# A change to a kernel

A Trainium2 kernel in Tile. Each change is traced through the code before it is run; then its result is given, and at the end why.

## The inputs

From the reference program:

~~~python
D_MODEL = 1024
BATCH = 1
SEQ = 256
DEPTH = 2
GRID_W = 64
CTX_LEN = 256
MIX_HALF = D_MODEL // 2
RET_HEADS = 4
RET_DV = MIX_HALF // RET_HEADS
RET_DK = RET_DV // 2
RET_DECAY_BASE = 5
GLA_HEADS = 4
GLA_DV = MIX_HALF // GLA_HEADS
GLA_DK = GLA_DV // 2
GLA_GATE_RANK = 16
GLA_GATE_TAU = 16.0
SCAN_CHUNK = 64
RET_QK = RET_HEADS * RET_DK
RET_V = RET_HEADS * RET_DV
GLA_QK = GLA_HEADS * GLA_DK
GLA_V = GLA_HEADS * GLA_DV
EVEN_SPLITS = (RET_QK, RET_QK, RET_V, RET_V, GLA_QK, GLA_QK, GLA_V, GLA_V, 2 * GLA_GATE_RANK)
EVEN_PROJ = 2 * RET_QK + 2 * RET_V + 2 * GLA_QK + 2 * GLA_V + 2 * GLA_GATE_RANK
ATT_HEAD_DIM = 64
ATT_Q_HEADS = D_MODEL // ATT_HEAD_DIM
ATT_GROUP = 4
ATT_KV_HEADS = ATT_Q_HEADS // ATT_GROUP
WINDOW = 128
ATT_BLOCK = 128
ATT_QW = ATT_Q_HEADS * ATT_HEAD_DIM
ATT_KVW = ATT_KV_HEADS * ATT_HEAD_DIM
ATT_PROJ = ATT_QW + 2 * ATT_KVW
ROPE_BASE = 10000.0
D_FF = 4 * D_MODEL
DEEPNORM_ALPHA = (2.0 * DEPTH) ** 0.25
LN_EPS = 1e-5
RMS_EPS = 1e-6
def setup_inputs(seed=0):
    out = dict(first_inputs(seed))
    for name, value in second_inputs(seed + 1).items():
        if name != "x":
            out[name + "_2"] = value
    return out
def setup_inputs(seed=0):
    import zlib
    import numpy as np
    out = dict(_drawn_inputs(seed))
    spreads = {}
    factors = {'ev_gla_gk_b': 8.0,
     'ev_gla_norm_g': 8.0,
     'od_sink': 8.0,
     'norm1_g_2': 4.004,
     'norm2_g_2': 7.382,
     'lb_logits_2': 7.178,
     'rec_out_g_2': 8.0,
     'q_norm_g_2': 8.0,
     'k_norm_g_2': 8.0,
     'idx_k_norm_g_2': 6.263,
     'idx_k_norm_b_2': 7.14,
     'attn_out_g_2': 8.0,
     'b_rg_2': 8.0,
     'b_re_2': 28.753}
    for name, (base, spread) in spreads.items():
        noise = np.random.default_rng([zlib.crc32(name.encode()), seed]).standard_normal(out[name].shape)
        drawn = base * np.exp(spread * noise) if base else spread * noise
        out[name] = __import__('jax').numpy.asarray(drawn.astype(out[name].dtype))
    for name, factor in factors.items():
        out[name] = (out[name] * factor).astype(out[name].dtype)
    return out
~~~

## The kernel

This version passes the check below. Parts that the changes do not touch are left out, as marked.

~~~python
import math
from contextlib import ExitStack
import numpy as np
import concourse.bass as bass
import concourse.tile as tile
from concourse import mybir
F32 = mybir.dt.float32
F32R = mybir.dt.float32r
BF = mybir.dt.bfloat16
I32 = mybir.dt.int32
AF = mybir.ActivationFunctionType
OP = mybir.AluOpType
AX = mybir.AxisListType
PS = bass.MemoryType.PSUM
# ... lines 15 to 21 stand in the diff
    f = np.float32
    c = {}
    c["ident"] = np.eye(128)
    le = (i[:, None] <= i[None, :]).astype(f)
    ge = (i[:, None] >= i[None, :]).astype(f)
    c["gla_f"] = np.concatenate([le - le[:, 63:64], le, 1 - le], 1) / 16
# ... lines 28 to 38 left out
    pos = np.where(d[:, None] < 32, (tok // 64)[None, :], (tok % 64)[None, :]).astype(f)
    ang = (pos * inv[d % 16][:, None]).astype(f)
# ... lines 41 to 43 left out
    pm = np.zeros((128, 128), f)
# ... lines 45 to 54 left out
    for h in (64, 32, 16, 8, 4, 2, 1):
        base = (i // (2 * h)) * 2 * h
        last = base + h - 1
        second = i > last
        a = i[:, None]
        m_ = np.where(second[None, :], (a > last[None, :]) & (a <= i[None, :]), (a > i[None, :]) & (a <= last[None, :]))
        lev.append(m_)
        msk.append((base[:, None] == base[None, :]) & ~second[:, None] & second[None, :])
    msk.append(np.eye(128))
# ... lines 64 to 66 left out
    adm = np.where(ch[None, :] <= ch[:, None], 0, NEG)
# ... lines 68 to 71 left out
    bk = np.where(r > 0, 16, 0) + np.where(n < 8, n, big)
    oh = np.zeros((128, 384), f)
    oh[bk, np.arange(384)] = 1
    c["buck"] = oh
    c["anti"] = np.eye(128)[::-1]
    c["lt"] = (i[:, None] < i[None, :]).astype(f)
    c["slot"] = np.broadcast_to(i[None, :], (128, 128))
    c["tie"] = np.broadcast_to(np.tile(4.0 - np.arange(4), 8)[None, :], (128, 32))
# ... lines 80 to 87 stand in the diff
    mc[5] = u
    mcb = np.broadcast_to(mc.reshape(1, 96 + 32)[:, :96], (128, 96))
    own = np.stack([(i[:, None] < np.array(PAIR_H)[None, :]), (i[:, None] >= np.array(PAIR_H)[None, :])], 2)
    c["moe"] = np.concatenate([mcb, own.reshape(128, 16).astype(f)], 1)
    return {k: np.ascontiguousarray(v, dtype=f) for k, v in c.items()}
CONSTS = shape_constants()
COFF = {}
_o = 0
for _k, _v in CONSTS.items():
    COFF[_k] = (_o, _v.shape[1])
    _o += _v.shape[1]
NCONST = _o
def const_array():
    return np.concatenate([CONSTS[k] for k in COFF], axis=1)
def emit(tc, I, out, taps=None, stop=None):
# ... lines 103 to 105 left out
    def nm(p):
        cnt[0] += 1
        return f"{p}{cnt[0]}"
    pe, ve, ac, po, sy = nc.tensor, nc.vector, nc.scalar, nc.gpsimd, nc.sync
    cp = st.enter_context(tc.tile_pool(name="const", bufs=1))
    wr = st.enter_context(tc.tile_pool(name="wraw", bufs=5))
    wh = st.enter_context(tc.tile_pool(name="whi", bufs=4))
    wl = st.enter_context(tc.tile_pool(name="wlo", bufs=4))
# ... lines 114 to 119 left out
    def pst(tag, shape=(128, 512)):
        return psum["pool"].tile(list(shape), F32, name=nm(tag + "_"), tag=tag, bufs=psum["tags"][tag])
    dp = st.enter_context(tc.tile_pool(name="dram", bufs=1, space=DR))
    ap_ = st.enter_context(tc.tile_pool(name="act", bufs=1))
    def tap(name, ap):
        if taps and name in taps:
            sy.dma_start(taps[name], ap)
# ... lines 127 to 137 left out
    def mt(tag, shape=(128, 512), dt=F32):
        pool, bufs, _ = misc[tag]
        return pool.tile(list(shape), dt, name=nm(tag + "_"), tag=tag, bufs=bufs)
    def t2(dt=F32, shape=(128, 512)):
        return mt("t2", shape, dt)
# ... lines 143 to 148 left out
    misc_tags(0, t2=8, ro=4, md=6, e2=3, t1=8)
    def t4(dt=F32, shape=(128, 1024)):
        return ap_.tile(list(shape), dt, name=nm("t4_"), tag="b4", bufs=NB["b4"])
    def sm(shape=(128, 16), dt=F32):
        return ap_.tile(list(shape), dt, name=nm("sm_"), tag="sm", bufs=NB["sm"])
    def mmps(shape=(128, 512)):
        return pst("g", shape)
    def xps(shape=(128, 512)):
        return pst("x", shape)
    psum_tags(g=4, x=4)
    CT = {}
    def cload(names, eng=None):
        for n in names:
            o, w = COFF[n]
            CT[n] = cp.tile([128, w], F32, name="c_" + n)
# ... lines 164 to 191 left out
    def rsqrt(o, i, eps, scale=None):
# ... lines 193 to 197 left out
    def act(o, i, fn, **k):
        return ac.activation(o, i, fn, **k)
    def split(src, hi, lo, heng=None, leng=None):
# ... lines 201 to 205 left out
    def wload(src):
        k, f = src.shape[1], src.shape[2]
        r = wr.tile([128, 2048], F32, name=nm("wr_"), tag="wr")
        v = r[:, :k * f].rearrange("p (k f) -> p k f", k=k)
        sy.dma_start(v, src)
        return v
    def wsplit(v, pairs=False, lengs=(None,), own=None):
        nk, f = v.shape[1], v.shape[2]
        per = min(nk, 1024 // f)
        o = []
        for p in range(0, nk, per):
            h = own() if own else wh.tile([128, 1024], F32R, name=nm("wh_"), tag="wh")
            l = own() if own else wl.tile([128, 1024], F32R, name=nm("wl_"), tag="wl")
            h, l = [x_[:, :per * f].rearrange("p (k f) -> p k f", k=per) for x_ in (h, l)]
            src = v[:, p:p + per]
            if pairs:
                for a in range(2):
                    split(src.rearrange("p k (a i d) -> p a k i d", a=2, i=4)[:, a],
                          h.rearrange("p k (i a d) -> p a k i d", a=2, i=4)[:, a],
                          l.rearrange("p k (i a d) -> p a k i d", a=2, i=4)[:, a])
            else:
                split(src, h, l, leng=lengs[p // per % len(lengs)])
            o += [(h[:, j], l[:, j]) for j in range(per)]
        return o
    def h4(dt=F32R):
        return ap_.tile([128, 1024], dt, name=nm("h4_"), tag="b4", bufs=NB["b4"])
    class Opnd:
        def __init__(self, ntok, nk=8):
# ... lines 234 to 243 left out
        def span(self, k, nk, c0, c1):
            g, j = divmod(k, self.per)
            return self._v(self.hi[g])[:, j:j + nk, c0:c1], self._v(self.lo[g])[:, j:j + nk, c0:c1]
        def __getitem__(self, k):
            return self.pair(k)
    def kview(w2d, k0, nk, c0, ncol):
        return w2d[k0 * 128:(k0 + nk) * 128, c0:c0 + ncol].rearrange("(k p) f -> p k f", p=128)
    HF = (slice(0, 512), slice(512, 1024))
    def c128(c):
        return slice(c * 128, (c + 1) * 128)
    def mm3(ps, ah, al, bh, bl, start, stop):
        pe.matmul(ps, ah, bh, start=start, stop=False)
        pe.matmul(ps, ah, bl, start=False, stop=False)
        pe.matmul(ps, al, bh, start=False, stop=stop)
    def gemm_f(w2d, c0, ncol, aT, ntok, evac, pairs=False, mid=None):
        nm_ = ncol // 128
        ps = [mmps((128, ntok)) for _ in range(nm_)]
        for half in range(2):
# ... lines 262 to 273 left out
    def mm_t(ps, aT, tsl, k, w, start, stop, cs=slice(None)):
# ... lines 275 to 279 left out
        ps = {t: mmps((128, ncol)) for t in toks}
        for half in range(2):
# ... lines 282 to 289 left out
    act(csil, crow, AF.Exp, scale=-1.0)
    ve.tensor_scalar(csil, csil, 1.0, None, op0=OP.add)
# ... lines 292 to 302 left out
    MOD = [(I["w_mod"][0], cT1, I["b_mod"][0], 2), (I["w_mod"][1], cT1, I["b_mod"][1], 2),
# ... lines 304 to 311 left out
    def mods_ev(i, blk, ps_of=xps):
        w2d, cT, _, _ = MOD[i]
        ev = biases.pop((i, blk), None) or bias_in(i, blk)
        ps = ps_of((128, 128))
        for half in range(2):
# ... lines 317 to 331 left out
    def mods_steps(blocks):
        def one_k(S, k):
            i, blk, n = S["of"]
            w2d, cT, _, _ = MOD[i]
# ... lines 336 to 345 left out
        def sum_up(S):
            i, blk, n = S["of"]
            ps = xps((128, 128))
            for a in range(4):
                for r in range(n):
                    pe.matmul(ps[32 * a:32 * a + 32, :], oneh[:, r], S["s"][r][:, c128(a)], start=r == 0, stop=r == n - 1,
                              skip_group_check=True, tile_position=(0, 32 * a))
# ... lines 353 to 355 left out
        def turn(S):
            i, blk, n = S["of"]
            if blk not in (4, 5, 10, 11):
                mods_col(i, blk, S["ev"])
        P = Q = None
        for i, blk in blocks:
            S = {"of": (i, blk, 2 if i == 0 or (i == 1 and blk < 4) else 1)}
# ... lines 363 to 391 left out
        hi, lo = dst.span(k, nk, c0, c0 + n)
        split(hv, hi, lo, heng=ve)
    def transpose_in(srcs, dst, c0, sc, bi, ks=range(0, 8, 2)):
# ... lines 395 to 406 left out
    W = I["ev_w_in"][0]
# ... lines 408 to 413 left out
        w2d, cT, b, _ = MOD[0]
        ev, ps = md(), xps((128, 128))
# ... lines 416 to 418 left out
        for half in range(2):
            w = wr.tile([128, 4, 512], F32, name=nm("wr_"), tag="wr")
# ... lines 421 to 468 left out
    act(u, ex, AF.Identity, scale=-1.0, bias=one)
    act(lg, u, AF.Ln)
    ve.tensor_scalar(mk, u, 1.0, None, op0=OP.is_equal)
# ... lines 472 to 511 left out
        sq = t2()
        po.tensor_tensor(sq, o, o, op=OP.mult)
        ss = sm((128, 4))
# ... lines 515 to 527 left out
        ps = xps()
        for a in range(4):
            pe.transpose(ps[:, c128(a)], y[:, c128(a)], ident)
        hi, lo = yT[kchunk]
# ... lines 532 to 553 left out
    ps = xps()
# ... lines 555 to 579 left out
    gemm_f(W, 1536, 512, hT, 512, ev_f(qb, kb, 0.125, 1.0), mid=low_gates)
# ... lines 581 to 651 left out
    for h_, (o, ss) in enumerate(heads):
# ... lines 653 to 660 left out
    dec, att = {}, {}
    def ret_decay(head):
        lf, lb = lg[:, head:head + 1], lg[:, 4 + head:5 + head]
        D = t4()
# ... lines 665 to 689 left out
        att[head] = Ax, Ac
# ... lines 691 to 699 left out
    for h_, (o, ss) in enumerate(heads):
# ... lines 701 to 707 left out
    ps = xps((128, 64))
# ... lines 709 to 711 left out
    def sc_bias(i, j, cs, cb, name, nrow=2):
        s_ = cp.tile([128, nrow, 8], F32, name=name + "s")
        b_ = cp.tile([128, nrow, 8], F32, name=name + "b")
# ... lines 715 to 721 left out
    def brow1024(src_ap, eng=None):
        t_ = t4()
        (eng or po).dma_start(t_, bass.AP(tensor=src_ap.tensor, offset=src_ap.offset, ap=[[0, 128], [1, 1024]]))
# ... lines 725 to 735 left out
        po.tensor_tensor(z, z, rows[0], op=OP.mult)
        po.tensor_tensor(z, z, rows[1], op=OP.add)
# ... lines 738 to 747 left out
        for _ in range(n):
# ... lines 749 to 768 left out
    ps = {t: mmps() for t in (2, 3, 0, 1)}
    for half in (1, 0):
# ... lines 771 to 778 left out
    for half in (1, 0):
        for k, x_ in enumerate(wsplit(wload(kview(Wo, half * 4, 4, 512, 512)))):
# ... lines 781 to 799 left out
        hi, lo = hid[j]
        split(s, hi, lo)
    W1, W2 = I["mlp_w1"][0], I["mlp_w2"][0]
# ... lines 803 to 811 left out
        ps = mmps()
# ... lines 813 to 817 left out
    ps = [mmps() for _ in range(4)]
# ... lines 819 to 903 left out
    po.dma_start(sinkr, bass.AP(tensor=I["od_sink"].tensor, offset=I["od_sink"].offset, ap=[[0, 128], [1, 16]]))
    nsink = cp.tile([128, 16], F32, name="nsink")
    for cb in range(2):
        ve.tensor_scalar(nsink[:, cb * 8:cb * 8 + 8].rearrange("p (m h) -> p m h", h=2),
                         sinkr[:, cb * 8:cb * 8 + 8].rearrange("p (h m) -> p m h", h=2), -1.0, None, op0=OP.mult)
    W = I["od_w_qkv"][0]
    def rope(raw, dst):
        ps = xps((128, 256))
        pe.matmul(ps, CT["perm"], raw, start=True, stop=True)
        tmp = t1()
# ... lines 914 to 943 left out
    for cb in range(2):
        def ev_q(m, ps, cb=cb):
# ... lines 946 to 955 left out
    T_ = [dict() for _ in pairs]
    def a_scores(i):
        cb, tq, m = pairs[i]
        s_ = T_[i]["s"] = pst("s", (128, 2, 512))
        qs = slice(m * 256 + tq * 128, m * 256 + tq * 128 + 128)
        ks = slice(cb * 512, cb * 512 + 512)
# ... lines 962 to 969 left out
        cb, tq, m = pairs[i]
# ... lines 971 to 976 left out
        s_, nmx = T_[i]["s"], T_[i]["nmx"]
        e, den = t4(), sm((128, 4))
# ... lines 979 to 996 left out
        cb, tq, m = pairs[i]
# ... lines 998 to 1036 left out
    W = I["od_w_out"][0]
    def od_out(cb, half):
        r = wr.tile([128, 2048], F32, name=nm("wr_"), tag="wr")
# ... lines 1040 to 1049 left out
    for cb in range(2):
# ... lines 1051 to 1064 left out
    W1, W2 = I["mlp_w1"][1], I["mlp_w2"][1]
# ... lines 1066 to 1086 left out
            sB2 = cp.tile([128, 8], F32, name="sB2")
# ... lines 1088 to 1129 left out
        for hf in range(2):
# ... lines 1131 to 1134 left out
        ss = sm((128, 1))
# ... lines 1136 to 1139 left out
    def x2_chain(a):
        zz, w_ = x2[a], t4()
        tmp = [e2(), e2()] if a == 0 else [xsq[:, hf] for hf in HF]
        bs, mv = sm((128, 2, 6)), sm((128, 2))
        for hf in range(2):
# ... lines 1145 to 1150 left out
        ss = rms_rows(zz, w_ if a else xsq)
# ... lines 1152 to 1160 left out
    W = I["w_in_2"][0]
# ... lines 1162 to 1185 left out
    def ev_qk(dst, cc):
        def f(t, ps):
            sq = t2()
            act(sq, ps, AF.Square)
            ss = sm((128, 8))
# ... lines 1191 to 1194 left out
            def turn():
                p2 = xps((128, 4, 128))
                for m in range(4):
                    pe.transpose(p2[:, m], sq[:, m * 128:(m + 1) * 128], ident)
                act(dst.rearrange("p (m n) -> p m n", m=4)[:, :, t * 128:(t + 1) * 128], p2, AF.Copy,
                    scale=colp[:, cc:cc + 1])
            later.append(turn)
        return f
    PROJ = [("t", 512, ev_rf), ("f", 0, ev_rq), ("t", 1536, ev_rg), ("t", 1024, ev_to(vv)),
            ("f", 3584, ev_iq), ("t", 2048, ev_qk(aqT, 0)), ("t", 2560, ev_qk(akT, 1)), ("t", 3072, ev_to(av))]
    pw, pp = {}, {}
    def p_split(n):
        if n < 2 * len(PROJ):
            g, half = divmod(n, 2)
            kind, c0, _ = PROJ[g]
            src = kview(W, half * 4, 4, c0, 512) if kind == "t" else kview(W, 0, 8, c0 + half * 256, 256)
            pw[n] = wsplit(wload(src), lengs=(po, po) if n == 1 else (ve, po))
    def p_step(n):
        p_split(n + 1)
        g, half = divmod(n, 2)
        kind, c0, evac = PROJ[g]
# ... lines 1216 to 1240 left out
    misc_tags(0, t2=10, t1=5)
# ... lines 1242 to 1246 left out
    o_, w_ = COFF["hl"]
# ... lines 1248 to 1262 left out
    ps = xps((72, 256))
# ... lines 1264 to 1270 left out
    for t in range(2):
        ps = xps((128, 72))
# ... lines 1273 to 1283 left out
        def turn(t=t, n_=n_):
            ps2 = xps((128, 128))
            pe.transpose(ps2, n_, ident)
            act(ikT[:, t * 128:(t + 1) * 128], ps2, AF.Identity, scale=colp[:, 2:3], bias=colp[:, 3:4])
# ... lines 1288 to 1290 left out
        ps = xps((128, 4, 128))
# ... lines 1292 to 1297 left out
    for t in range(2):
        act(ft[t], ft[t], AF.Ln)
        hi, lo = t2(F32R), t2(F32R)
# ... lines 1301 to 1311 left out
    ps = xps((8, 384))
# ... lines 1313 to 1319 left out
    U = [dict() for _ in range(8)]
    def h_decay(u):
        h, t = divmod(u, 2)
        D = U[u]
        pc = pst("c", (128, 2, 512))
        for hf, rhs in ((0, hlA[:, 0:512]), (1, hlB if t else hlA[:, 512:1024])):
# ... lines 1326 to 1335 left out
    def h_scores(u):
        h, t = divmod(u, 2)
        D = U[u]
        ps = pst("s", (128, 8, 128))
# ... lines 1340 to 1351 left out
    def h_out(u):
        h, t = divmod(u, 2)
        D = U[u]
# ... lines 1355 to 1363 left out
    def scores(tq):
        nk = 128 * (tq + 1)
        sc, work = t1()[:, :nk], t1()[:, :nk]
        scw[tq] = sc, work
        per = 512 // nk
        groups = [[2 * (j + i) + o for j in range(per)] for i in range(0, 4, per) for o in range(2)]
        for gi, grp in enumerate(groups):
# ... lines 1371 to 1377 left out
            for j, hh in enumerate(grp):
                first = admt[:, 0:128] if tq == 0 else admt[:, 128:384]
# ... lines 1380 to 1382 left out
    def top8(tq, rnd):
        sc, work = scw[tq]
        src = work if rnd else sc
# ... lines 1386 to 1393 left out
    for u in range(10):
# ... lines 1395 to 1413 left out
        if u == 5:
            biases.update({b_: bias_in(*b_) for b_ in fills})
        if u == 6:
            Bt = [t4(), t4()]
            for h in range(8):
                b_ = btab[h, :]
                po.dma_start(Bt[h // 4][:, (h % 4) * 256:(h % 4) * 256 + 256],
                             bass.AP(tensor=b_.tensor, offset=b_.offset, ap=[[1, 128], [1, 256]]))
    for a in rounds:
        top8(*a)
# ... lines 1424 to 1448 stand in the diff
    def up_in(wn, srcs):
        got = [[], []]
        for half in range(2):
# ... lines 1452 to 1474 stand in the diff
        act(sq, O[t], AF.Square)
        ss = sm((128, 4))
        ve.tensor_reduce(ss, sq.rearrange("p (a b) -> p a b", a=4), axis=AX.X, op=OP.add)
        rsqrt(ss, ss, 1e-6, 1.0 / 128)
        for h in range(4):
            ve.scalar_tensor_tensor(sq[:, c128(h)], O[t][:, c128(h)], ss[:, h:h + 1],
                                    rgs[:, t * 512 + h * 128:t * 512 + h * 128 + 128], op0=OP.mult, op1=OP.mult)
        out_T(sq, 0, t)
    pairs = [(tq, m) for tq in (1, 0) for m in range(4)]
    T_ = [dict() for _ in pairs]
    den = {tq: sm((128, 8)) for tq in range(2)}
    oo = {}
    def d_scores(i):
        tq, m = pairs[i]
        nk = 128 * (tq + 1)
        T_[i]["s"] = []
        for hd in range(2):
            s_ = pst("s", (128, nk))
            T_[i]["s"].append(s_)
            pr = slice(64 * hd, 64 * hd + 64)
            hh = 2 * m + hd
            pe.matmul(s_, aqT[pr, m * 256 + tq * 128:m * 256 + tq * 128 + 128], akT[pr, m * 256:m * 256 + nk],
                      start=True, stop=False, skip_group_check=True)
# ... lines 1498 to 1500 left out
    def d_max(i):
        nmx = T_[i]["nmx"] = sm((128, 2))
        for hd in range(2):
            ve.tensor_reduce(nmx[:, hd:hd + 1], T_[i]["s"][hd], axis=AX.X, op=OP.max, negate=True)
    def d_exp(i):
        tq, m = pairs[i]
        s_, nmx = T_[i]["s"], T_[i]["nmx"]
        e = T_[i]["e"] = t2(F32, (128, 2, 128 * (tq + 1)))
        for hd in range(2):
            act(e[:, hd], s_[hd], AF.Exp, bias=nmx[:, hd:hd + 1], accum_out=den[tq][:, 2 * m + hd:2 * m + hd + 1])
    def d_turn(i):
        tq, m = pairs[i]
        pt = T_[i]["pt"] = pst("t", (128, 2, tq + 1, 128))
# ... lines 1514 to 1516 left out
    def d_evac(i):
        tq, m = pairs[i]
        pT = T_[i]["pT"] = t2(F32, (128, 2, tq + 1, 128))
        act(pT.rearrange("p a b c -> p (a b c)"), T_[i]["pt"].rearrange("p a b c -> p (a b c)"), AF.Copy)
    def d_av(i):
        tq, m = pairs[i]
        if m == 0:
            oo[tq] = pst("o", (128, 8, 64))
        for hd in range(2):
            hh = 2 * m + hd
# ... lines 1527 to 1559 stand in the diff
    ac.dma_start(brt[:, 0:4], bass.AP(tensor=I["b_rg_2"].tensor, offset=I["b_rg_2"].offset, ap=[[0, 128], [1, 4]]))
# ... lines 1561 to 1566 stand in the diff
            pe.matmul(ps, bB2[:, k:k + 1].to_broadcast([128, 128]), wg[:, k], start=k == 0, stop=k == 7)
        ve.tensor_add(brt, brt, ps)
    d_scores(0)
    d_max(0)
    for i in range(9):
        if i + 1 < 8:
# ... lines 1573 to 1580 left out
            d_av(i - 1)
        if i < 8:
            d_turn(i)
        if i in (0, 1):
            rec_out(1 - i)
# ... lines 1586 to 1600 stand in the diff
            early["w3_2"] = up_in("w3_2", pair0)
            early["w2_2"] = down_in(pair0)
    x3 = x2
    def x3_add(t, cb):
# ... lines 1605 to 1611 stand in the diff
            pe.transpose(ps[:, j], x3[t][:, c128(4 * cb + j)], ident)
        xT = t2(F32, (128, 4, 128))
        act(xT, ps, AF.Copy)
        if cb == 0:
            lps[t] = pst("t" if t else "o", (128, 20))
        for j in range(4):
            pe.matmul(lps[t], xT[:, j], wgs[:, 4 * cb + j], start=cb + j == 0, stop=cb + j == 4)
    def rms_in(t):
        ss = cp.tile([128, 4], F32, name=f"rr{t}")
        sq = t4()
        for hf in range(2):
            act(sq[:, HF[hf]], x3[t][:, HF[hf]], AF.Square, accum_out=ss[:, hf:hf + 1])
        ve.tensor_tensor(ss[:, 2:3], ss[:, 0:1], ss[:, 1:2], op=OP.add)
        rr[t] = ss[:, 2:3]
        return rsqrt(ss[:, 2:3], ss[:, 2:3], 1e-6, 1.0 / 1024)
    def parts_in(t):
        hi, lo = xhl[t] = h4(), h4()
        a = act(hi, x3[t], AF.Copy, scale=rr[t])
        ve.scalar_tensor_tensor(lo, x3[t], rr[t], hi.bitcast(F32), op0=OP.mult, op1=OP.subtract)
        return a
    def late(after, fn):
        with ExitStack() as es:
            for i_ in after:
                es.enter_context(tc.issue_after(i_.ins))
# ... lines 1636 to 1657 stand in the diff
        return
    R_ = t2()
    off = 0
    def shaped(v, shape):
        if len(shape) == 2:
            return v.rearrange("p (a b) -> p a b", a=shape[0])
        if len(shape) == 3:
            return v.rearrange("p (a b c) -> p a b c", a=shape[0], b=shape[1])
        return v
    def rv(*shape):
        nonlocal off
        n = int(np.prod(shape))
        v = R_[:, off:off + n]
        off += n
        return shaped(v, shape)
    tie = CT["tie"][:, 0:8].rearrange("p (a b) -> p a b", a=2)
    places, keys, room, sign, base, number = [CT["moe"][:, 16 * j:16 * j + 16] for j in range(6)]
    own = CT["moe"][:, 96:112].rearrange("p (a b) -> p a b", a=8)
    lgt = rv(2, 20)
    for t in (1, 0):
        ve.scalar_tensor_tensor(lgt[:, t], lps[t], rr[t], brt, op0=OP.mult, op1=OP.add)
    gm, g_oh, tm2 = rv(2, 1), rv(2, 4), rv(2, 1)
    def first_max(src, oh, mx):
        ve.tensor_reduce(mx, src, axis=AX.X, op=OP.max)
        ve.tensor_tensor(oh, src, mx.to_broadcast([128, 2, 4]), op=OP.is_equal)
        ve.tensor_tensor(oh, oh, tie, op=OP.mult)
        ve.tensor_reduce(tm2, oh, axis=AX.X, op=OP.max)
        return ve.tensor_tensor(oh, oh, tm2.to_broadcast([128, 2, 4]), op=OP.is_equal)
    gl = lgt[:, :, 0:4]
    first_max(gl, g_oh, gm)
    em = rv(2, 4, 4)
    ein = rv(2, 4)
    ve.tensor_tensor(em, lgt[:, :, 4:20].rearrange("p t (g e) -> p t e g", g=4),
                     g_oh[:, :, None, :].to_broadcast([128, 2, 4, 4]), op=OP.mult)
    ve.tensor_reduce(ein, em, axis=AX.X, op=OP.add)
    oh1, oh2, m1, m2, en2 = rv(2, 4), rv(2, 4), rv(2, 1), rv(2, 1), rv(2, 4)
# ... lines 1694 to 1700 stand in the diff
    late((aft1,), lambda: parts_in(0))
# ... lines 1702 to 1712 stand in the diff
    ve.scalar_tensor_tensor(key, ps[:, 2], 32.0, keys, op0=OP.mult, op1=OP.add)
# ... lines 1714 to 1751 stand in the diff
    ve.tensor_tensor(big[:, 0], pm, number[:, None, :].to_broadcast([128, 16, 16]), op=OP.mult)
    ve.tensor_reduce(eid, big[:, 0], axis=AX.X, op=OP.add)
    ei = cp.tile([128, 16], I32, name="ei")
    ve.tensor_copy(ei, eid)
    def placed(dst, src):
        ve.tensor_tensor(big, pm[:, None].to_broadcast([128, 2, 16, 16]), src[:, :, None, :].to_broadcast([128, 2, 16, 16]), op=OP.mult)
# ... lines 1758 to 1766 stand in the diff
    act(eg, eg, AF.Exp)
    ve.tensor_reduce(gate, eg, axis=AX.X, op=OP.add)
    ew, w1_, w2_, comb = rv(2, 1), rv(2, 1), rv(2, 1), rv(2, 4)
    ve.tensor_tensor(ew, m2, m1, op=OP.subtract)
    act(ew, ew, AF.Exp)
    ve.scalar_tensor_tensor(w1_, ew, 1.0, gate, op0=OP.add, op1=OP.mult)
    ve.reciprocal(w1_, w1_)
    ve.tensor_tensor(w2_, w1_, ew, op=OP.mult)
    ve.tensor_tensor(comb, oh1, w1_.to_broadcast([128, 2, 4]), op=OP.mult)
    ve.tensor_tensor(oh2, oh2, w2_.to_broadcast([128, 2, 4]), op=OP.mult)
    ve.tensor_tensor(comb, comb, oh2, op=OP.add)
    cw, cws = rv(2, 16), rv(2, 16)
# ... lines 1779 to 1785 stand in the diff
    g2 = brow1024(mods_dram[2][0, 5120:6144])
# ... lines 1787 to 1794 stand in the diff
        if PAIR_H[p] == 64:
            return [(0, 64, 0), (64, 64, 1)]
        return [(c, 32, int(c >= PAIR_H[p])) for c in range(0, 128, 32)]
    def put(t, cs):
        sy.dma_start(out[0, t * 128:(t + 1) * 128, cs], acc[t][:, cs])
    def up(p, w):
# ... lines 1801 to 1807 stand in the diff
        ps = xps((128, 4, 128))
        for m in range(4):
            pe.transpose(ps[:, m], he[:, m * 128:(m + 1) * 128], ident)
        hT_ = t2()
        act(hT_, ps.rearrange("p a b -> p (a b)"), AF.Copy)
        return hT_
    def scatter_in(p):
        ps = xps((128, 2, 128))
        for t in range(2):
            pe.transpose(ps[:, t], Gr[t][:, c128(p)].bitcast(F32), ident)
# ... lines 1818 to 1840 stand in the diff
                    pe.matmul(ps, gt[:, c128(t)], y[2 * hf + part], start=part == 0, stop=part == 1)
                ve.tensor_add(acc[t][:, HF[hf]], ps, acc[t][:, HF[hf]])
                if end:
# ... lines 1844 to 1858 stand in the diff
        ve.tensor_reduce(ov2[:, 0:1], over, axis=AX.XY, op=OP.max)
        ps = xps((128, 2))
        pe.matmul(ps[:, 0:1], ones, ov2[:, 0:1], start=True, stop=True)
        ve.tensor_scalar(ov2[:, 1:2], ps[:, 0:1], 1.0, None, op0=OP.min)
        ve.tensor_copy(ovi, ov2[:, 1:2])
    def gated(p, pa, pb):
        sg, he = t2(), t2()
        act(sg, pa, AF.Silu)
        ve.scalar_tensor_tensor(he, pb, cbs[:, p:p + 1], sg, op0=OP.mult, op1=OP.mult)
        return he
    W1, W2, W3 = {0: early["w1_2"]}, {0: early["w2_2"]}, {0: early["w3_2"]}
    Y, S_ = {}, {}
    def fetch(*what):
        for wn, p in what:
            if p > 7:
                continue
# ... lines 1875 to 1913 stand in the diff
        xT = [t4(), t4()]
        for t in range(2):
            xr = t4()
            sy.dma_start(xr, x3_dram[t * 128:(t + 1) * 128, :])
            act(xr, xr, AF.Copy, scale=rr[t])
            for k in range(8):
                ps = xps((128, 128))
                pe.transpose(ps, xr[:, c128(k)], ident)
                act(xT[t][:, c128(k)], ps, AF.Identity, scale=sB2[:, k:k + 1], bias=bB2[:, k:k + 1])
        for u in range(16):
            src = expert_at(u)
            w = {}
            for t in range(2):
                h = []
                for wn in ("w1_2", "w3_2"):
                    ps = mmps()
                    for half in range(2):
                        v = wload(kview(src(wn), half * 4, 4, 0, 512))
                        for k in range(4):
                            pe.matmul(ps, xT[t][:, c128(half * 4 + k)], v[:, k], start=half + k == 0, stop=half + k == 4)
                    h.append(ps)
                sg, he = t2(), t2()
                act(sg, h[0], AF.Silu)
                ve.scalar_tensor_tensor(he, h[1], cov[:, t, u:u + 1], sg, op0=OP.mult, op1=OP.mult)
                hT_ = turn(he)
                yp = [xps(), xps()]
                for half in range(2):
                    v = wload(kview(src("w2_2"), half * 2, 2, 0, 1024))
                    for m in range(2):
                        for hf in range(2):
                            pe.matmul(yp[hf], hT_[:, c128(half * 2 + m)], v[:, m, HF[hf]], start=half + m == 0, stop=half + m == 2,
                                      skip_group_check=True)
# ... lines 1946 to 1953 left out
def kernel(**inputs):
# ... lines 1955 to 1957 left out
    arrays, I = {}, {}
    data = dict(inputs)
    data["consts"] = const_array()
    for name, a in data.items():
        a = np.ascontiguousarray(a)
        arrays[name + "_in"] = a
        I[name] = nc.dram_tensor(name + "_in", a.shape, mybir.dt.from_np(a.dtype), kind="ExternalInput").ap()
# ... lines 1965 to 1969 left out
~~~

## The check

Each version is built for the chip and then run in the instruction-level simulator with its race detector on. The run must end, and the outputs must be finite and agree with the reference within bounds. A version can fail by a data race, a semaphore race, a deadlock, NaN or inf, wrong values, a read of memory that it has not written, or a refusal by the build. The simulator fills memory that was never written with NaN and refuses most reads of bytes that still belong to an earlier tile. Tile gives a tile its slot at its first write; tiles of one tag take their slots in the order in which the code first writes them, while other ready work may be reordered; a deadlock over slots is found when the kernel is built.

## Change 1, to the kernel above

~~~diff
--- before.py
+++ after.py
@@ -15,7 +15,7 @@
 DR = bass.MemoryType.DRAM
 ALPHA = 4.0 ** 0.25
 NEG = -1.0e30
-PAIR_H = (64, 96, 96, 96, 64, 64, 64, 64)
+PAIR_H = (64, 64, 96, 96, 96, 64, 64, 64)
 BUCKET_FROM = (12, 16, 23, 32, 46, 64, 91)
 def shape_constants():
     i = np.arange(128)
@@ -80,8 +80,8 @@
     u = np.arange(16)
     first = u < 8
     mc = np.zeros((8, 16), f)
-    mc[0] = np.where(first, np.where(u == 0, 0, u + 1), np.where(u == 8, 1, 24 - u))
-    mc[1] = np.where(u == 0, 3.0e6, np.where(u == 1, 2.0e6, 15 - u))
+    mc[0] = np.where(first, np.where(u < 2, 2 * u, u + 2), np.where(u < 10, 2 * u - 15, 25 - u))
+    mc[1] = np.where(u < 4, 1.0e6 * (5 - u), 15 - u)
     mc[2] = np.array([PAIR_H[p] for p in range(8)] + [128 - PAIR_H[p] for p in range(8)])
     mc[3] = np.where(first, 1, -1)
     mc[4] = np.where(first, -1, 128)
@@ -1424,25 +1424,21 @@
     psum_tags(s=2, t=1, o=1, g=4)
     misc_tags(1, wx=2, md=3)
     homes = {"n": 0}
+    HOMES, HOMES_ON = "bbxxrrrrrbbhhhh", "xxrrrrrbbbhhhh"
     def w_in_rows(src):
         n = homes["n"]
         homes["n"] += 1
         k = src.shape[1] // 2
-        if n < 2:
+        home = HOMES[n] if n < 15 else HOMES_ON[(n - 15) % 14]
+        if home in "xr":
+            r = mt("wx", (128, 2048)) if home == "x" else wr.tile([128, 2048], F32, name=nm("wr_"), tag="wr")
+            sy.dma_start(r.rearrange("p (k f) -> p k f", k=2 * k), src)
+            r = r.rearrange("p (k f) -> p k f", k=2 * k)
+            return [r[:, j] for j in range(2 * k)]
+        if home == "b":
             ts = [t4() for _ in range(2)]
         else:
-            n = (n - 2) % 11
-            if n < 2:
-                r = mt("wx", (128, 2048))
-            elif n < 7:
-                r = wr.tile([128, 2048], F32, name=nm("wr_"), tag="wr")
-            else:
-                r = None
-                ts = [wh.tile([128, 1024], F32, name=nm("wh_"), tag="wh"), wl.tile([128, 1024], F32, name=nm("wl_"), tag="wl")]
-            if r is not None:
-                sy.dma_start(r.rearrange("p (k f) -> p k f", k=2 * k), src)
-                r = r.rearrange("p (k f) -> p k f", k=2 * k)
-                return [r[:, j] for j in range(2 * k)]
+            ts = [wh.tile([128, 1024], F32, name=nm("wh_"), tag="wh"), wl.tile([128, 1024], F32, name=nm("wl_"), tag="wl")]
         for j, t_ in enumerate(ts):
             sy.dma_start(t_.rearrange("p (k f) -> p k f", k=k), src[:, j * k:(j + 1) * k])
         return [t_.rearrange("p (k f) -> p k f", k=k)[:, j] for t_ in ts for j in range(k)]
@@ -1452,23 +1448,28 @@
             for a in range(2):
                 got[a] += w_in_rows(kview(srcs[a](wn), half * 4, 4, 0, 512))
         return got
-    def down_in(srcs):
-        got = [[], []]
+    def down_in(srcs, end=False):
+        got = [[[], []], [[], []]]
         for half in range(2):
             for a in range(2):
-                got[a] += w_in_rows(kview(srcs[a]("w2_2"), half * 2, 2, 0, 1024))
+                if end:
+                    got[a][half] = w_in_rows(kview(srcs[a]("w2_2"), 0, 4, half * 512, 512))
+                    continue
+                for r in w_in_rows(kview(srcs[a]("w2_2"), half * 2, 2, 0, 1024)):
+                    for hf in range(2):
+                        got[a][hf].append(r[:, HF[hf]])
         return got
-    pair0 = [lambda wn, e=e: I[wn][0, e] for e in range(2)]
+    pair0, pair1 = [[lambda wn, e=e: I[wn][0, e] for e in (p, p + 1)] for p in (0, 2)]
     early = {}
     mixT = Opnd(256)
-    def out_T(y, k0, t):
-        ps = pst("t", (128, 4, 128))
-        for m in range(4):
+    def out_T(y, k0, t, nk=4):
+        ps = pst("t", (128, nk, 128))
+        for m in range(nk):
             pe.transpose(ps[:, m], y[:, m * 128:(m + 1) * 128], ident)
-        hi, lo = mixT.span(k0, 4, t * 128, t * 128 + 128)
-        for m in range(4):
-            act(hi[:, m], ps[:, m], AF.Copy, scale=ocol[:, k0 + m:k0 + m + 1])
-            ve.scalar_tensor_tensor(lo[:, m], ps[:, m], ocol[:, k0 + m:k0 + m + 1], hi[:, m].bitcast(F32),
+        for m in range(nk):
+            hi, lo = mixT.span(k0 + m, 1, t * 128, t * 128 + 128)
+            act(hi[:, 0], ps[:, m], AF.Copy, scale=ocol[:, k0 + m:k0 + m + 1])
+            ve.scalar_tensor_tensor(lo[:, 0], ps[:, m], ocol[:, k0 + m:k0 + m + 1], hi[:, 0].bitcast(F32),
                                     op0=OP.mult, op1=OP.subtract)
     def rec_out(t):
         sq = t2()
@@ -1527,33 +1528,35 @@
             for c in range(tq + 1):
                 pe.matmul(oo[tq][:, hh], T_[i]["pT"][:, hd, c], av[:, c * 512 + hh * 64:c * 512 + hh * 64 + 64],
                           start=c == 0, stop=c == tq, skip_group_check=True)
-    def att_out(tq):
-        o = oo[tq]
-        rd = sm((128, 8))
-        ve.reciprocal(rd, den[tq])
-        at = t2(F32, (128, 8, 64))
-        ve.tensor_tensor(at, o, rd[:, :, None].to_broadcast([128, 8, 64]), op=OP.mult)
-        tap(f"att{tq}", at.rearrange("p h d -> p (h d)"))
-        sq = t2(F32, (128, 8, 64))
+    def att_out(tq, h0=0, n=8):
+        rd = sm((128, n))
+        ve.reciprocal(rd, den[tq][:, h0:h0 + n])
+        at = t2(F32, (128, n, 64))
+        ve.tensor_tensor(at, oo[tq][:, h0:h0 + n], rd[:, :, None].to_broadcast([128, n, 64]), op=OP.mult)
+        sq = t2(F32, (128, n, 64))
         ve.tensor_tensor(sq, at, at, op=OP.mult)
-        ss = sm((128, 8))
+        ss = sm((128, n))
         ve.tensor_reduce(ss, sq, axis=AX.X, op=OP.add)
         rsqrt(ss, ss, 1e-6, 1.0 / 64)
-        ve.tensor_tensor(at, at, ss[:, :, None].to_broadcast([128, 8, 64]), op=OP.mult)
+        ve.tensor_tensor(at, at, ss[:, :, None].to_broadcast([128, n, 64]), op=OP.mult)
         return at.rearrange("p h d -> p (h d)")
     W = I["w_out_2"][0]
     g1 = brow1024(mods_dram[2][0, 2048:3072])
     ow, ops = {}, {}
     def ow_split(half, cb):
-        ow[half, cb] = wsplit(wload(kview(W, half * 4, 4, cb * 512, 512)), lengs=(ve, po))
-    def o_mm(half, t, cb):
+        ow[half, cb] = wsplit(ow_raw.pop((half, cb)), lengs=(ve, po))
+    ow_raw = {}
+    def ow_load(half, cb):
+        ow_raw[half, cb] = wload(kview(W, half * 4, 4, cb * 512, 512))
+    def o_mm(half, t, cb, ks=range(4)):
         if half == 0:
             ops[t, cb] = mmps()
-        for k in range(4):
+        for k in ks:
             mm_t(ops[t, cb], mixT, c128(t), half * 4 + k, ow[half, cb][k], half == 0 and k == 0, half == 1 and k == 3)
     rt = t4()
     wg, wgs = [rt[:, o:o + 160].rearrange("p (k n) -> p k n", k=8) for o in (400, 560)]
     ones, brt = rt[:, 720:848], rt[:, 848:868]
+    ltb, onesb = [rt[:, o:o + 64].bitcast(BF) for o in (884, 948)]
     cload_into(rt, ["lt", "slot", "tie", "moe"])
     ac.dma_start(wg[:, :, 0:4], I["w_rg_2"][0].rearrange("(k p) f -> p k f", p=128))
     ac.dma_start(wg[:, :, 4:20], I["w_re_2"][0].rearrange("(k p) f -> p k f", p=128))
@@ -1561,6 +1564,8 @@
     ac.dma_start(brt[:, 4:20], bass.AP(tensor=I["b_re_2"].tensor, offset=I["b_re_2"].offset, ap=[[0, 128], [1, 16]]))
     def router_in():
         po.memset(ones, 1.0)
+        po.memset(onesb, 1.0)
+        act(ltb, CT["lt"], AF.Copy)
         ve.tensor_tensor(wgs, wg, sB2[:, :, None].to_broadcast([128, 8, 20]), op=OP.mult)
         ps = pst("s", (128, 20))
         for k in range(8):
@@ -1586,15 +1591,20 @@
         if i == 6:
             router_in()
         if i in (1, 2):
+            ow_load(0, i - 1)
             ow_split(0, i - 1)
+            ow_load(1, i - 1)
         if i in (4, 5, 6, 7):
-            o_mm(0, 1 - (i - 4) // 2, i % 2)
+            o_mm(0, 1 - i % 2, (i - 4) // 2)
         if i == 5:
             at1 = att_out(1)
+        if i == 7:
+            out_T(at1, 4, 1)
+            at0 = att_out(0, 0, 4)
+        if i in (6, 8):
+            ow_split(1, i // 2 - 3)
         if i == 8:
-            out_T(at1, 4, 1)
-        if i in (6, 7):
-            ow_split(1, i - 6)
+            out_T(at0, 4, 0, 2)
         if i == 2:
             early["w1_2"] = up_in("w1_2", pair0)
         if i == 7:
@@ -1605,7 +1615,7 @@
         cs = HF[cb]
         tmp = t2()
         ve.tensor_mul(tmp, ops[t, cb], g1[:, cs])
-        ve.tensor_add(x3[t][:, cs], x3[t][:, cs], tmp)
+        return ve.tensor_add(x3[t][:, cs], x3[t][:, cs], tmp)
     def logits_half(t, cb):
         ps = pst("s", (128, 4, 128))
         for j in range(4):
@@ -1636,22 +1646,22 @@
             fn()
     x3_dram = dp.tile([256, 1024], F32, name="x3_dram")
     xhl, lps, rr = [None, None], [None, None], [None, None]
-    at0 = att_out(0)
+    at0 = att_out(0, 4, 4)
     for cb in range(2):
         o_mm(1, 1, cb)
         x3_add(1, cb)
-    out_T(at0, 4, 0)
+        o_mm(1, 0, cb, range(2))
+    out_T(at0, 6, 0, 2)
     logits_half(1, 0)
     rms_in(1)
-    o_mm(1, 0, 0)
-    x3_add(0, 0)
+    for cb in range(2):
+        o_mm(1, 0, cb, range(2, 4))
+        aft0 = x3_add(0, cb)
     logits_half(1, 1)
-    o_mm(1, 0, 1)
-    logits_half(0, 0)
-    x3_add(0, 1)
-    logits_half(0, 1)
-    aft0 = rms_in(0)
-    parts_in(1)
+    for cb in range(2):
+        logits_half(0, cb)
+    rms_in(0)
+    late((aft0,), lambda: parts_in(1))
     tap("x3", x3[0])
     if stop == "mix":
         st.close()
@@ -1694,7 +1704,8 @@
     first_max(ein, oh1, m1)
     ve.scalar_tensor_tensor(en2, oh1, -3.0e38, ein, op0=OP.mult, op1=OP.add)
     first_max(en2, oh2, m2)
-    s4, sel = rv(2, 4), rv(2, 4, 4)
+    s4 = rv(2, 4)
+    sel = rt[:, 868:884].bitcast(BF).rearrange("p (t g e) -> p t g e", t=2, g=4)
     ve.tensor_tensor(s4, oh1, oh2, op=OP.add)
     aft1 = ve.tensor_tensor(sel, g_oh[:, :, :, None].to_broadcast([128, 2, 4, 4]),
                             s4[:, :, None, :].to_broadcast([128, 2, 4, 4]), op=OP.mult)
@@ -1702,11 +1713,11 @@
     sel = sel.rearrange("p t g e -> p t (g e)")
     psum_tags(g=4, x=4)
     ps = xps((128, 3, 16))
-    pe.matmul(ps[:, 0:2].rearrange("p a b -> p (a b)"), CT["lt"], sel.rearrange("p a b -> p (a b)"), start=True, stop=False,
+    pe.matmul(ps[:, 0:2].rearrange("p a b -> p (a b)"), ltb, sel.rearrange("p a b -> p (a b)"), start=True, stop=False,
               skip_group_check=True)
-    pe.matmul(ps[:, 1], ones, sel[:, 0], start=False, stop=False, skip_group_check=True)
+    pe.matmul(ps[:, 1], onesb, sel[:, 0], start=False, stop=False, skip_group_check=True)
     for t in range(2):
-        pe.matmul(ps[:, 2], ones, sel[:, t], start=False, stop=t == 1, skip_group_check=True)
+        pe.matmul(ps[:, 2], onesb, sel[:, t], start=False, stop=t == 1, skip_group_check=True)
     rk1 = rv(2, 16)
     ve.scalar_tensor_tensor(rk1, ps[:, 0:2], 1.0, sel, op0=OP.add, op1=OP.mult)
     key = rv(16)
@@ -1714,38 +1725,59 @@
     Gr = [h4() for _ in range(2)]
     pos = rv(2, 16)
     over, cov = rv(2, 16), cp.tile([128, 2, 16], F32, name="cov")
-    def slots_of(dst, v, cols, eng):
-        n = v.shape[2]
-        o_, r_, s_, b_ = [x_[:, None, cols].to_broadcast([128, 2, n]) for x_ in (over[:, 0], room, sign, base)]
-        o_ = over[:, :, cols]
-        eng.tensor_tensor(o_, v, r_, op=OP.is_gt)
-        eng.tensor_tensor(dst, v, s_, op=OP.mult)
-        eng.tensor_tensor(dst, dst, b_, op=OP.add)
-        eng.scalar_tensor_tensor(dst, o_, 1000.0, dst, op0=OP.mult, op1=OP.add)
-    def one_hot(p):
+    def slots_of(dst, v, by):
+        sh = [128, 2] + list(v.shape[2:])
+        r_, s_, b_ = [by(x_[:, None])[:, 0][:, None].to_broadcast(sh) for x_ in (room, sign, base)]
+        o_ = by(over)
+        ve.tensor_tensor(o_, v, r_, op=OP.is_gt)
+        ve.tensor_tensor(dst, v, s_, op=OP.mult)
+        ve.tensor_tensor(dst, dst, b_, op=OP.add)
         for t in (1, 0):
+            ve.scalar_tensor_tensor(dst[:, t], o_[:, t], 1000.0, dst[:, t], op0=OP.mult, op1=OP.add)
+    def one_hot(p, ts=(1, 0)):
+        for t in ts:
             d = Gr[t][:, c128(p)]
             ve.tensor_scalar(d, CT["slot"], pos[:, t, p:p + 1], None, op0=OP.is_equal)
             a = ve.scalar_tensor_tensor(d, CT["slot"], pos[:, t, 8 + p:9 + p], d.bitcast(F32), op0=OP.is_equal, op1=OP.add)
         return a
-    slots_of(pos[:, :, 0:9:8], rk1[:, :, 0:2], slice(0, 9, 8), ve)
-    aft0 = one_hot(0)
-    xg = [t4() for _ in range(8)]
-    def gather(k, p0, p1):
+    def by_pair(x):
+        return x.rearrange("p t (h q) -> p t q h", h=2)[:, :, 0:2]
+    slots_of(by_pair(pos), rk1[:, :, 0:4].rearrange("p t (q h) -> p t q h", q=2), by_pair)
+    for t in (1, 0):
+        for p in range(2):
+            aft0 = one_hot(p, (t,))
+    xg = {}
+    xt = {p0: [t4() for _ in range(n)] for p0, n in ((0, 2), (6, 2), (2, 4))}
+    def gather(p0, p1, apart=False):
         n = (p1 - p0) * 128
-        ps = xps((128, n))
-        for t in (1, 0):
+        per = 1024 // n
+        ts = xt[p0]
+        g_ = [ts[k // per][:, k % per * n:k % per * n + n] for k in range(8)]
+        for p in range(p0, p1):
+            xg[p] = [x_[:, c128(p - p0)] for x_ in g_]
+        b = 512 // n
+        ps = [None] * (8 // b)
+        def mm(k, t):
+            if ps[k // b] is None:
+                ps[k // b] = xps((128, b, n))
             for part in range(2):
-                pe.matmul(ps, xhl[t][part][:, c128(k)], Gr[t][:, p0 * 128:p1 * 128], start=part == 0 and t == 1,
-                          stop=part == 1 and t == 0)
-        act(xg[k][:, p0 * 128:p1 * 128], ps, AF.Identity, scale=sB2[:, k:k + 1], bias=bB2[:, k:k + 1])
+                pe.matmul(ps[k // b][:, k % b], xhl[t][part][:, c128(k)], Gr[t][:, p0 * 128:p1 * 128],
+                          start=part == 0 and t == 1, stop=part == 1 and t == 0, skip_group_check=True)
+        if apart:
+            for k in range(8):
+                mm(k, 1)
+        for k in range(8):
+            if not apart:
+                mm(k, 1)
+            mm(k, 0)
+            act(g_[k], ps[k // b][:, k % b], AF.Identity, scale=sB2[:, k:k + 1], bias=bB2[:, k:k + 1])
     order = st.enter_context(ExitStack())
     order.enter_context(tc.manual_schedule(engines={mybir.EngineType.PE, mybir.EngineType.SP}))
-    for k in range(8):
-        gather(k, 0, 1)
+    gather(0, 2, True)
     rnk, eid = rv(16), cp.tile([128, 16], F32, name="eid")
     pm = t2()[:, 0:256].rearrange("p (a b) -> p a b", a=16)
-    ve.tensor_tensor(pm, key[:, None, :].to_broadcast([128, 16, 16]), key[:, :, None].to_broadcast([128, 16, 16]), op=OP.is_gt)
+    with tc.issue_after(aft0.ins):
+        ve.tensor_tensor(pm, key[:, None, :].to_broadcast([128, 16, 16]), key[:, :, None].to_broadcast([128, 16, 16]), op=OP.is_gt)
     ve.tensor_reduce(rnk, pm, axis=AX.X, op=OP.add)
     ve.tensor_tensor(pm, rnk[:, None, :].to_broadcast([128, 16, 16]), places[:, :, None].to_broadcast([128, 16, 16]), op=OP.is_equal)
     big = t2().rearrange("p (t a b) -> p t a b", t=2, a=16)
@@ -1758,9 +1790,9 @@
         return ve.tensor_reduce(dst, big, axis=AX.X, op=OP.add)
     rks = rv(2, 16)
     placed(rks, rk1)
-    for c0 in (1, 9):
-        slots_of(pos[:, :, c0:c0 + 7], rks[:, :, c0:c0 + 7], slice(c0, c0 + 7), ve)
-    for p in range(1, 4):
+    for c0 in (2, 10):
+        slots_of(pos[:, :, c0:c0 + 6], rks[:, :, c0:c0 + 6], lambda x: x[:, :, c0:c0 + 6])
+    for p in (6, 7):
         one_hot(p)
     eg, gate = rv(2, 4), rv(2, 1)
     ve.tensor_tensor(eg, gl, gm.to_broadcast([128, 2, 4]), op=OP.subtract)
@@ -1779,7 +1811,7 @@
     ve.tensor_tensor(cw.rearrange("p t (g e) -> p t g e", g=4), g_oh[:, :, :, None].to_broadcast([128, 2, 4, 4]),
                      comb[:, :, None, :].to_broadcast([128, 2, 4, 4]), op=OP.mult)
     placed(cws, cw)
-    for p in range(4, 8):
+    for p in range(2, 6):
         one_hot(p)
     for t in range(2):
         po.dma_start(x3_dram[t * 128:(t + 1) * 128, :], x3[t])
@@ -1787,8 +1819,8 @@
     acc = x3
     SP = mybir.EngineType.SP
     def expert_at(u):
-        if u in (0, 8):
-            return pair0[u // 8]
+        if u % 8 < 2:
+            return (pair0, pair1)[u % 8][u // 8]
         v = nc.values_load(ei[0:1, u:u + 1], engines=(SP,), min_val=0, max_val=15)
         return lambda wn: I[wn][0][bass.ds(v, 1)].rearrange("a d f -> (a d) f")
     def columns(p):
@@ -1801,7 +1833,7 @@
         ps = mmps()
         for k in range(8):
             for c, n, a in columns(p):
-                pe.matmul(ps[c:c + n, :], xg[k][:, p * 128 + c:p * 128 + c + n], w[a][k], start=k == 0, stop=k == 7,
+                pe.matmul(ps[c:c + n, :], xg[p][k][:, c:c + n], w[a][k], start=k == 0, stop=k == 7,
                           skip_group_check=True, tile_position=(0, c))
         return ps
     def turn(he):
@@ -1818,23 +1850,22 @@
         g_ = t1(F32R)
         act(g_, ps.rearrange("p a b -> p (a b)"), AF.Copy)
         return g_
-    def down(hT_, p, w, end):
+    def down(hT_, p, w, gt=None):
         yp = [xps(), xps()]
-        order = [(m, hf) for m in range(4) for hf in range(2)]
-        if end:
-            order[4:] = [(m, hf) for hf in range(2) for m in (2, 3)]
         y = [t2(F32R) for _ in range(4)]
-        for m, hf in order:
+        for m, hf in [(m, hf) for m in range(4) for hf in range(2)] if gt is None else [(m, hf) for hf in range(2) for m in range(4)]:
             for c, n, a in columns(p):
-                pe.matmul(yp[hf][c:c + n, :], hT_[:, m * 128 + c:m * 128 + c + n], w[a][m][:, HF[hf]], start=m == 0, stop=m == 3,
+                pe.matmul(yp[hf][c:c + n, :], hT_[:, m * 128 + c:m * 128 + c + n], w[a][hf][m], start=m == 0, stop=m == 3,
                           skip_group_check=True, tile_position=(0, c))
             if m == 3:
                 yf = t2()
                 ve.tensor_mul(yf, yp[hf], g2[:, HF[hf]])
                 split(yf, y[2 * hf], y[2 * hf + 1])
+                if gt is not None:
+                    scatter(gt, y, [hf], True)
         return y
-    def scatter(gt, y, end):
-        for hf in range(2):
+    def scatter(gt, y, hfs=range(2), end=False):
+        for hf in hfs:
             for t in range(2):
                 ps = mmps()
                 for part in range(2):
@@ -1844,15 +1875,14 @@
                     put(t, HF[hf])
     cbs = cp.tile([128, 8], F32, name="cbs")
     ovi = cp.tile([128, 1], I32, name="ovi")
-    def slot_weights():
-        ps = xps((128, 8, 2))
-        for p in range(8):
-            for t in range(2):
-                pe.matmul(ps[:, p], Gr[t][:, c128(p)].bitcast(F32), cws[:, t, p:p + 9:8], start=t == 0, stop=t == 1,
-                          skip_group_check=True)
-        cb2 = rv(8, 2)
-        ve.tensor_tensor(cb2, ps, own, op=OP.mult)
-        ve.tensor_reduce(cbs, cb2, axis=AX.X, op=OP.add)
+    cb2s = rv(8, 2)
+    def slot_weights(p):
+        ps = xps((128, 2))
+        for t in range(2):
+            pe.matmul(ps, Gr[t][:, c128(p)].bitcast(F32), cws[:, t, p:p + 9:8], start=t == 0, stop=t == 1)
+        cb2 = cb2s[:, p]
+        ve.tensor_tensor(cb2, ps, own[:, p], op=OP.mult)
+        ve.tensor_reduce(cbs[:, p:p + 1], cb2, axis=AX.X, op=OP.add)
     def left_over():
         ve.tensor_tensor(cov, over, cws, op=OP.mult)
         ov2 = rv(2)
@@ -1875,39 +1905,41 @@
             if p not in S_:
                 S_[p] = [expert_at(p), expert_at(8 + p)]
             D = {"w1_2": W1, "w2_2": W2, "w3_2": W3}[wn]
-            D[p] = down_in(S_[p]) if wn == "w2_2" else up_in(wn, S_[p])
+            D[p] = down_in(S_[p], p == 7) if wn == "w2_2" else up_in(wn, S_[p])
     S_[0] = pair0
     fetch(("w1_2", 1))
     pa = up(0, W1.pop(0))
-    for k in range(8):
-        gather(k, 1, 4)
-    slot_weights()
     fetch(("w3_2", 1))
+    slot_weights(0)
     pb = up(0, W3.pop(0))
     he = gated(0, pa, pb)
-    for k in range(8):
-        gather(k, 4, 8)
-    left_over()
-    fetch(("w1_2", 2), ("w2_2", 1))
+    fetch(("w1_2", 2))
+    gather(6, 8)
     tr = turn(he), scatter_in(0)
-    Y[0] = down(tr[0], 0, W2.pop(0), False)
+    Y[0] = down(tr[0], 0, W2.pop(0))
+    fetch(("w2_2", 1))
     pa = up(1, W1.pop(1))
-    scatter(tr[1], Y.pop(0), False)
+    scatter(tr[1], Y.pop(0))
+    gather(2, 6)
+    slot_weights(1)
     fetch(("w3_2", 2))
     pb = up(1, W3.pop(1))
     he = gated(1, pa, pb)
+    left_over()
     for p in range(2, 8):
         fetch(("w1_2", p + 1))
         pa = up(p, W1.pop(p))
-        fetch(("w2_2", p))
+        slot_weights(p)
+        fetch(*[("w2_2", p), ("w3_2", p + 1)][::1 if p < 6 else -1])
+        if p == 7:
+            pb = up(p, W3.pop(p))
         tr = turn(he), scatter_in(p - 1)
-        Y[p - 1] = down(tr[0], p - 1, W2.pop(p - 1), False)
-        fetch(("w3_2", p + 1))
-        pb = up(p, W3.pop(p))
+        Y[p - 1] = down(tr[0], p - 1, W2.pop(p - 1))
+        if p < 7:
+            pb = up(p, W3.pop(p))
         he = gated(p, pa, pb)
-        scatter(tr[1], Y.pop(p - 1), False)
-    tr = turn(he), scatter_in(7)
-    scatter(tr[1], down(tr[0], 7, W2.pop(7), True), True)
+        scatter(tr[1], Y.pop(p - 1))
+    down(turn(he), 7, W2.pop(7), scatter_in(7))
     order.close()
     ovn = nc.values_load(ovi[0:1, 0:1], min_val=0, max_val=1)
     with tc.If(ovn > 0):
~~~

### Trace

1. Hunks in order.
 - `PAIR_H` and `mc[0]`, `mc[1]`: capacities, and the places of experts 0 to 3, now fixed.
 - `HOMES`, `w_in_rows`: weight loads over tags wx (2), wr (5), b4, wh/wl (4 each).
 - `down_in`, `out_T`, `att_out`: half-row lists, `nk` chunks, head subsets.
 - `ow_load`, `o_mm`: loads kept raw in wr, `ks` ranges.
 - `ltb`, `onesb`, `sel`: bf16 views in `rt`.
 - Loop trips and tail: reordered output projection.
 - Rank matmuls in bf16; `slots_of` with a view function; `one_hot` with `ts`.
 - `gather`: several k packed into one x bank, with `apart`.
 - `slot_weights(p)`, `down`/`scatter` merged for the end, new fetch order.

2. Constants. Slots u=0,1 give places 0,2; u=8,9 give 1,3; u=2..7 give 4..9; u=10..15 give 15..10. All sixteen ranks occur once. Keys 5e6, 4e6, 3e6, 2e6 fix experts 0..3 at ranks 0..3, so expert 2 sits at slot 1 and expert 3 at slot 9. `expert_at` gives `pair1[0]`=2 for u=1 and `pair1[1]`=3 for u=9. These agree.

3. bf16 views. The constants lt, slot, tie, moe take 128+128+32+112 = 400 columns of `rt`; wg ends at 560, wgs at 720, ones at 848, brt at 868, sel at 884, ltb at 948, onesb at 1012, under 1024. `router_in` writes ltb and onesb at i=6, and `sel` is written before its matmul. Values are 0 and 1, exact in bf16, with sums in fp32 PSUM. In `ps` of (128,3,16) only the first matmul has start=True, so `ps[:, 1]` adds to what that matmul wrote and `ps[:, 2]` finds clear bits. Closed.

4. `slots_of` for the first two pairs. `by_pair(pos)` is [128,2,2,2] over slots {0,1,8,9} as (q,h); rk1[:, :, 0:4] as (q,h) is expert 2q+h. Shapes and meaning agree. The broadcast of `room` passes through [128,1,2,2] to [128,2,2,2].

5. Can the output projection stick on wh? ow[0,*] holds four slots. ow[0,0] is last read at i=5 and ow[0,1] at i=7. ow[1,0] takes two at i=6, load n=11 one at i=7, and ow[1,1] its first at i=8. Its second waits for ow[1,0] chunks 0,1, which `o_mm(1, 0, 0, range(2))` frees before `o_mm(1, 1, 1)`. mixT chunks 4,5 for t=0 come from `out_T(at0, 4, 0, 2)`. Load n=8 waits for raw (1,1), but SP is not yet in manual order there, so n=11 can go ahead.

6. `att_out(0, 0, 4)` at i=7: `d_av(i - 1)` has been emitted through pair 6 (tq=0, m=2), so heads 0..5 exist and heads 0..3 are complete. The call after the loop reads heads 4..7. `den` columns match.

7. Fetch order. Loads n=12..15 are h,h,h,x; 16..19 are x,r,r,r; 20..23 are r,r,b,b. The wr slots hold n=4..8. n=17..20 reuse w3's slots after `up(0, W3)`, while n=21 needs n=8's slot, which `down(0)` frees. SP order puts n=22,23 (b4) behind n=21, and code order puts them ahead of the b4 writes of `gather(6, 8)`. Question: does `turn(he)` before `down(0)` then wait for an x bank held by that gather? Its four x tiles fill all four slots, so a cycle appears if the scheduler keeps the b4 first-write order strictly behind the blocked n=22. `NB["b4"]` is left out, and no printed line shows how the manual order and tag order interact when slots are free. It stays a possible failure.

8. `gather(0, 2, True)`: n = 256, `b = 512 // n` = 2, tile `xps((128, b, n))` = 2 KiB, exactly one bank. Each tile holds k=2j and k=2j+1. Start is `part == 0 and t == 1`, so it occurs once for each k.
 - First loop, all `mm(k, 1)`. k=0: part 0 with start=True clears the bank's bits and writes columns 0..255; part 1 adds.
 - k=1: part 0 with start=True lands in the same bank, columns 256..511. The Trainium skill's PSUM page says the first matmul of a group clears the written bits of the whole 2 KiB bank over the quadrants written, not only of its own columns. Data in columns 0..255 stays, but its bits are now clear.
 - Second loop, `mm(0, 0)`: both parts have start=False. Part 0 finds clear bits at columns 0..255 and overwrites; part 1 adds to that. The t=1 sum for k=0 is gone.
 - `mm(1, 0)`: its bits are still set, so it adds correctly.
 - Middle: k=4 is lost to k=5's start. Last: k=6 is lost to k=7's. Even k all lose tokens 128..255.

9. Does any line close this? `skip_group_check=True` only removes the objection to open groups. No memset precedes, and PE order is manual: `if apart: for k in range(8): mm(k, 1)` runs before every `mm(k, 0)`. Each matmul executes in issue order, so the overwrite occurs on every schedule. In the `apart=False` calls, `mm(k, 1)` and `mm(k, 0)` are adjacent, so a finished group keeps its data when the next start clears bits; `gather(6, 8)` with n=256 is sound, and `gather(2, 6)` has n=512, b=1.

10. Effect. `Gr` places each token in one column, so for a slot filled from t=1 the even chunks of `xg` become zero plus the bias `bB2`, since `mm(k, 0)` contributes 0 there. Pairs 0 and 1 (experts 0 to 3) see half of the 1024 features missing for those tokens. The result is finite but wrong, and `acc` for t=1 carries it to `out`.

11. The rest. `down` with `gt` scatters half hf from y[2*hf] and y[2*hf+1], just split. `down_in(..., True)` loads four k by 512 columns, matching `w[a][hf][m]`. `slot_weights(p)` precedes `gated(p)` for p=0, 1 and 2..7. `cb2s` takes 16 columns of `R_`, as before, while sel's 32 moved out.

12. Weighing. The cleared written bits in `gather(0, 2, True)` are certain on every schedule and give finite wrong values. The slot cycle of step 7 would show earlier, at build, but rests on lines left out and on the builder's behaviour. The forecast is wrong values.

Verdict before the run: it gives wrong values (chance of passing: 5 in 100).

### Result

The version deadlocked.

~~~text
DeadlockException: Deadlock detected!
Tile wr_2057_11537 (needed by I-11538, InstDMACopy from kernel.py::1435) is waiting for a slot of tag 'wr' of pool 'wraw' (bufs=5); all of that tag's slots are held by wr_1982_11100, wr_2049_11483, wr_2050_11485, wr_2051_11487, wr_2056_11535.
If the tiles on a line above must be live at the same time, raise bufs= for their tag or give some of them another tag.
  line 1998, in kernel: with tile.TileContext(nc) as tc:
~~~

## Trying a fix

Step 7 found this cycle. The waiting wr_2057 is load n=21; of the holders, wr_1982 is n=8, wr_2049 to wr_2051 are n=17 to 19, wr_2056 is n=20. The fix puts the gather writes ahead of n=22. Step 8's separate fault needs one start per bank.

~~~diff
--- before.py
+++ after.py
@@ -1763,5 +1763,5 @@
             for part in range(2):
                 pe.matmul(ps[k // b][:, k % b], xhl[t][part][:, c128(k)], Gr[t][:, p0 * 128:p1 * 128],
-                          start=part == 0 and t == 1, stop=part == 1 and t == 0, skip_group_check=True)
+                          start=part == 0 and t == 1 and k % b == 0, stop=part == 1 and t == 0, skip_group_check=True)
         if apart:
             for k in range(8):
@@ -1914,12 +1914,11 @@
     pb = up(0, W3.pop(0))
     he = gated(0, pa, pb)
-    fetch(("w1_2", 2))
     gather(6, 8)
     tr = turn(he), scatter_in(0)
     Y[0] = down(tr[0], 0, W2.pop(0))
-    fetch(("w2_2", 1))
     pa = up(1, W1.pop(1))
     scatter(tr[1], Y.pop(0))
     gather(2, 6)
+    fetch(("w1_2", 2), ("w2_2", 1))
     slot_weights(1)
     fetch(("w3_2", 2))
~~~

SP order and homes stay; both gathers now write b4 before n=22, so `down(0)` can free n=8. Fetching only after `gather(6, 8)` would leave n=22 to 24 ahead of the four tiles of `gather(2, 6)`, a larger b4 total. With one start per bank, odd k overwrites through cleared bits and even k keeps its sum. The risk is `NB["b4"]`, left out, and faults that the build error hid. A pass is likely. Chance of passing: 77 in 100.

The patched version passed the check.

The pass confirms both moves together: no slot cycle, and right values with one start per bank; neither hunk was run alone, nor was the patched version on a chip. It cures the fault for the check. It gives up having n=22 and n=23 ahead of the first b4 writes of `gather(6, 8)` and `gather(2, 6)`, and n=24 ahead of those of `gather(2, 6)`. Moving only `fetch(("w1_2", 2))` below `gather(6, 8)` is untried; the objection to it rested on the left-out `NB["b4"]`.

## Why change 1 failed

The check states the deciding rule: tiles of one tag are first written in code order. With SP and PE in manual order the cycle closes whatever `NB["b4"]` is. In the earlier kernel `gather(k, 0, 1)` first wrote all eight `xg` tiles before the first `fetch`, and no load after n=1 took b4. The second fault's rule: a start clears the written bits of the whole bank over the quadrants written. Each group here writes all four quadrants, so of two groups open together in a bank only the first issued may carry the start.

On a chip. The build stops while the instructions are being ordered, so no program exists and nothing reaches a chip.

The trace in hindsight. Step 7 went wrong only in its close. It named the whole chain, then called the cycle possible because "`NB["b4"]` is left out" and the interaction of the orders was not printed. No count of b4 slots was needed: the check prints that tiles of one tag are first written in code order, and `manual_schedule(engines={mybir.EngineType.PE, mybir.EngineType.SP})` fixes the other two orders. Step 12 then ranked a certain build failure below a run-time one. In step 10 the sentence that `Gr` places each token in one column is false: `one_hot` adds the matches for slots `p` and `8 + p`, so a token sent to both experts of a pair can fill two columns, and one sent to neither fills none. What the conclusion of step 10 needs is that each column takes at most one token, and that holds.

Steps 8 to 10 name a second fault, which the failing build never reached: the `start` at odd k clears written bits of the shared bank, as the Trainium skill's PSUM page states.

To carry over. When loads come to stand ahead of compute that first-writes tiles of the same tag, be it by a moved fetch, a new home for the loads or a later first write, and the load queue and the compute run in fixed order, follow each blocked load to the instruction that frees its slot and check whether that instruction stands behind the compute waiting its turn in the tag.
